# A change to a kernel

A Trainium2 kernel in raw Bass. Each change is traced through the code before it is run; then its result is given, and at the end why.

## The inputs

From the reference program:

~~~python
D_MODEL = 1024
BATCH = 1
SEQ = 256
DEPTH = 2
GRID_W = 64
CTX_LEN = 256
N_MIXERS = 4
HEAD_DIM = 64
ATTN_SCALE = HEAD_DIM ** -0.5
ROPE_THETA = 10000.0
NORM_EPS = 1e-6
Q_BLOCK = 128
N_MOD = 6
DA_HEADS = D_MODEL // (2 * HEAD_DIM)
NA_HEADS = D_MODEL // HEAD_DIM
NA_ROWS_MAX = 8
NA_COLS = 16
LRU_WIDTH = D_MODEL
LRU_BLOCK = 256
LRU_BLOCKS = LRU_WIDTH // LRU_BLOCK
LRU_CONV = 4
LRU_C = 8.0
GQA_Q_HEADS = D_MODEL // HEAD_DIM
GQA_KV_HEADS = GQA_Q_HEADS // 4
D_FF = 4 * D_MODEL
N_FOX = 6
N_DSA = 5
N_SB = 5
N_IDX_HEADS = 8
IDX_DIM = 64
TOPK_MAX = 256
N_MEM = 256
N_CA_HEADS = 4
CA_HEAD_DIM = 128
D_FF_2 = 2816
N_BRANCH = 3
HALF_STEP = 0.5
FGATE_BIAS_OFFSET = 3.0
FOX_W = N_FOX * HEAD_DIM
DSA_W = N_DSA * HEAD_DIM
SB_W = N_SB * HEAD_DIM
CA_W = N_CA_HEADS * CA_HEAD_DIM
IN_SPLITS = (3 * FOX_W, N_FOX, 3 * DSA_W, N_IDX_HEADS * IDX_DIM, IDX_DIM, N_IDX_HEADS, 3 * SB_W, N_BRANCH * D_MODEL)
_drawn_inputs = setup_inputs
def setup_inputs(seed=0):
    out = dict(first_inputs(seed))
    for name, value in second_inputs(seed + 1).items():
        if name != "x":
            out[name + "_2"] = value
    return out
def setup_inputs(seed=0):
    import zlib
    import numpy as np
    out = dict(_drawn_inputs(seed))
    spreads = {}
    factors = {'norm1_g': 6.374,
     'norm2_g': 3.005,
     'a_q_norm_g': 8.0,
     'a_k_norm_g': 8.0,
     'a_lambda_q1': 4.54,
     'a_lambda_k1': 5.833,
     'a_lambda_q2': 4.504,
     'a_lambda_k2': 5.464,
     'a_subln_g': 5.749,
     'b_q_norm_g': 8.0,
     'b_k_norm_g': 8.0,
     'b_rpb': 8.0,
     'ffn1_norm_2': 4.157,
     'mix_norm_2': 2.883,
     'b_fgate_2': 49.704,
     'ca_norm_2': 8.0,
     'mem_norm_2': 8.0,
     'ffn2_norm_2': 5.457,
     'final_norm_2': 7.895}
    for name, (base, spread) in spreads.items():
        noise = np.random.default_rng([zlib.crc32(name.encode()), seed]).standard_normal(out[name].shape)
        drawn = base * np.exp(spread * noise) if base else spread * noise
        out[name] = jnp.asarray(drawn.astype(out[name].dtype))
    for name, factor in factors.items():
        out[name] = (out[name] * factor).astype(out[name].dtype)
    return out
~~~

## The kernel

This version passes the check below. Parts that the changes do not touch are left out, as marked.

~~~python
import math
from contextlib import ExitStack
import numpy as np
import concourse.bass as bass
from concourse import mybir
F32 = mybir.dt.float32
F32R = mybir.dt.float32r
I32 = mybir.dt.int32
ALU = mybir.AluOpType
ACT = mybir.ActivationFunctionType
P = 128
D = 1024
KT = D // P
S = 256
CTX = slice(0, S)
LAT = slice(S, 2 * S)
ALL = slice(0, 2 * S)
DEPTH = 2
HEAD = 64
GRID_W = 64
FF1 = 4 * D
FF2 = 2816
N_MOD = 6
# ... lines 24 to 31 left out
NA_COLS, NA_ROWS_MAX = 16, 8
RPB_R, RPB_C = 2 * NA_ROWS_MAX - 1, 2 * NA_COLS - 1
N_FOX, N_DSA, N_SB, N_IDX = 6, 5, 5, 8
# ... lines 35 to 50 left out
RING = 3
SPLIT = 2
SLOT = 2048
# ... lines 54 to 69 left out
    parts = []
    def put(name, a):
        full = np.zeros((P, a.shape[1]), np.float32)
# ... lines 73 to 118 left out
        self.banks, self.full, self.free = banks, full, free
        self.n, self.emptied, self.where = 0, 0, {}
    def take(self, key):
        assert key not in self.where, key
# ... lines 123 to 127 left out
    def nth(self, key):
        return self.where[key] + 1
    def bank(self, key):
        t = self.where[key]
        assert t == self.emptied, (key, t, self.emptied)
        self.emptied += 1
        return self.banks[t % BANKS]
# ... lines 135 to 137 left out
    def more(self, sem, n=1):
        self.count[sem.name] = self.count.get(sem.name, 0) + n
        return self.count[sem.name]
def units(kind):
    if kind == "diff":
        return [(h, t, 512 if t >= 2 else 256) for h in range(DA_HEADS) for t in (2, 3, 0, 1)]
    if kind == "mem":
        return [(h, t, 256) for h in range(CA_HEADS) for t in range(2)]
    return [(h, t, P * (t + 1)) for h in range(N_FOX + N_DSA) for t in range(2)]
# ... lines 147 to 150 left out
def stick_step(i, lag):
# ... lines 152 to 158 stand in the diff
    return n if QK_MOD <= n <= LATER_MOD else None
# ... lines 160 to 162 left out
def program(nc, I, out):
    ctx = ExitStack()
    with ctx:
        start = (nc.sbuf_base + 31) // 32 * 32
        here, where = [start], {}
        ctx.enter_context(nc.sbuf_tensor("arena", [P, ARENA // 4], F32))
        def over(name, shape, at, dt=F32):
# ... lines 170 to 177 left out
        def sem(name):
            sems[name] = ctx.enter_context(nc.semaphore(name))
            return sems[name]
        XT = place("XT", [P, KT, 2 * S])
        HTh = place("HTh", [P, KT, 2 * S], F32R)
        HTl = place("HTl", [P, KT, 2 * S], F32R)
        HTf = over("HTf", [P, KT, 2 * S], where["HTh"])
        Oa = over("Oa", [P, KT, 2 * S], where["HTl"])
        BIG = place("BIG", [P, 14336])
# ... lines 187 to 190 left out
        ring = place("ring", [P, RING, SLOT])
        Wh = place("Wh", [P, SPLIT, SLOT], F32R)
        Wl = place("Wl", [P, SPLIT, SLOT], F32R)
        con = place("con", [P, PACK.shape[1]])
        cols = place("cols", [P, N_ROWS])
        MOD = place("MOD", [P, DEPTH, N_MOD * KT, 2])
# ... lines 197 to 204 left out
        T1, T2 = T12[:, 0, :], T12[:, 1, :]
# ... lines 206 to 209 left out
        TMP = place("TMP", [P, 2, 512])
# ... lines 211 to 221 left out
        fg = place("fg", [P, 2, N_FOX])
        fga = place("fga", [P, 2, N_FOX])
        def squares(k):
            return Pb[:, k, :] if k < 6 else Lb[:, k - 6, :]
        def C(name):
            a, n = CONST[name]
            return con[:, a:a + n]
        def big(at, tiles, width):
            return BIG[:, at:at + tiles * width].rearrange("p (t n) -> p t n", n=width)
# ... lines 231 to 241 left out
        bias = [BIG[:, 2048:4096], BIG[:, 12288:14336], HTf[:, 4:8, :], Oa[:, 4:8, :]]
        bias = [(x if c < 2 else x.rearrange("p a b -> p (a b)")).rearrange("p (t h k) -> p t h k", t=2, h=4)
                for c, x in enumerate(bias)]
# ... lines 245 to 253 stand in the diff
        memtok = big(12288, 2, D)
        otok = big(0, 2, D)
        def backward(x):
            return bass.AP(tensor=x.tensor, offset=x.offset + P - 1, ap=[list(x.ap[0]), [P, x.shape[1] // P], [-1, P]])
        def quarter(t, j):
            return t[:, j // 2, j % 2 * S:(j % 2 + 1) * S]
        def bias_rows(c):
            out = []
            for t in range(2):
                for r in range(2):
                    at = 4 * c * RPB_R * RPB_C + (NA_ROWS_MAX - 1 - 2 * t - r) * RPB_C + NA_COLS - 1
# ... lines 265 to 272 left out
        X_AT, MEM_AT = 8, 0
        O_AT = {"fox": 0, "dsa": 3, "sb": 6, "near": 0, "mem": 0}
# ... lines 275 to 277 left out
        a_full, a_free = sem("a_full"), sem("a_free")
        v_full, v_free = sem("v_full"), sem("v_free")
        A, V = Pool(pa, a_full, a_free), Pool(pv, v_full, v_free)
        w_ready = [sem(f"w_ready{i}") for i in range(RING)]
# ... lines 282 to 302 left out
        q_ready = sem("q_ready")
# ... lines 304 to 310 left out
        fb_ready = sem("fb_ready")
        ang_ok = sem("ang_ok")
        rope_ok = sem("rope_ok")
        fe_ready = sem("fe_ready")
# ... lines 315 to 320 stand in the diff
        m_ready = sem("m_ready")
        z_log = sem("z_log")
        z_one = sem("z_one")
        z_exp = sem("z_exp")
        z_att = sem("z_att")
        act_step = sem("act_step")
# ... lines 327 to 337 stand in the diff
        def columns_of_modulation(m):
            layer, n = later_modulation(m)
            return I["w_mod"][layer], n * 256
        def first_weights(i):
# ... lines 342 to 357 left out
            for c in range(FF1 // n + 1):
                if c < FF1 // n:
                    by_columns(I["w_mlp1"][i], c * n, (c + 1) * n)
                if c:
                    by_columns(I["w_mlp2"][i][(c - 1) * n:c * n], 0, D, SLOT // CHUNK)
# ... lines 363 to 379 stand in the diff
            w = I["w_in_2"][l]
            by_columns(w, O_FOX, 3 * FOX_W - 128)
            columns(w, O_DSA - 256, 256)
            for o in (O_DSA, O_SB):
# ... lines 384 to 387 left out
                columns(w, o + 3 * DSA_W - 256, 256)
# ... lines 389 to 400 stand in the diff
            by_columns(I["ca_w_o_2"][l], 0, D, 512)
            ffn_weights(I["ffn2_w_gu_2"][l], I["ffn2_w_down_2"][l])
# ... lines 403 to 407 left out
        raws = [i for i, b in enumerate(blocks) if not b[0]]
        def loaded(i):
# ... lines 410 to 423 stand in the diff
            return cols[:, ROWS[name] + k:ROWS[name] + k + n]
# ... lines 425 to 438 stand in the diff
            return [(q[:, j, :], qcols, "q") for j in range(8)] + [(k[:, j, :], ALL, "k") for j in range(8)]
# ... lines 440 to 447 left out
        for name, key in (("norm1", "norm1_g"), ("norm2", "norm2_g"), ("bmod", "b_mod"), ("ffn1", "ffn1_norm_2"),
                          ("mix", "mix_norm_2"), ("ca", "ca_norm_2"), ("mem", "mem_norm_2"), ("ffn2", "ffn2_norm_2"),
                          ("subln", "a_subln_g")):
            put_rows(name, I[key].rearrange("l (k p) -> (l k) p", p=P))
        put_rows("final", I["final_norm_2"].rearrange("(k p) -> k p", p=P))
        for name, key in (("aq", "a_q_norm_g"), ("ak", "a_k_norm_g"), ("bq", "b_q_norm_g"), ("bk", "b_k_norm_g")):
# ... lines 454 to 462 left out
        def _(pe):
# ... lines 464 to 481 left out
            def split_slot():
                p = state["split"]
                i = state["block"] = splits[p]
                state["split"] += 1
                pe.wait_ge(w_split, 2 * (p + 1))
                return view(Wh[:, p % SPLIT, :], i), view(Wl[:, p % SPLIT, :], i)
            def used(pool, key, block=None):
                done[state["block"] if block is None else block] = (pool.full, pool.nth(key))
# ... lines 490 to 493 left out
            def group3(pool, key, o, pairs, ready=False):
                if pool.taken():
                    pe.wait_ge(pool.free, pool.taken())
                bank = pool.take(key)
                for i, (a, b) in enumerate(pairs):
                    if ready:
                        pe.wait_ge(lo_ready, seen.more(lo_ready))
                    m = passes(o(bank), a, b, i == 0, i == len(pairs) - 1)
                m.then_inc(pool.full, 1)
            def group(pool, key, o, pairs):
                if pool.taken():
                    pe.wait_ge(pool.free, pool.taken())
                bank = pool.take(key)
                for i, (a, b, ready) in enumerate(pairs):
                    if ready is not None:
                        ready()
                    last = i == len(pairs) - 1
                    mm(o(bank), a, b, i == 0, last, pool.full if last else None)
            def ht(cols_):
                return lambda k: (HTh[:, k, cols_], HTl[:, k, cols_])
            def hx(k):
                return quarter(HTh, X_AT + k), quarter(HTl, X_AT + k)
            def quarters(at, rows=lambda k: slice(0, P)):
                return lambda k: (quarter(HTh, at(k))[rows(k), :], quarter(HTl, at(k))[rows(k), :])
# ... lines 518 to 541 left out
            def tokens_major(pool, key, w, toks, n=256, c=0):
                for t, tok in enumerate(toks):
                    if isinstance(tok, tuple):
                        x = [[quarter(y, tok[0] + k)[:, tok[1] * P:(tok[1] + 1) * P] for y in (HTh, HTl)] for k in range(KT)]
                    else:
                        x = [(HTh[:, k, tok], HTl[:, k, tok]) for k in range(KT)]
                    group3(pool, (key, t), lambda b: b[:, 0:n],
                           [(x[k], (w[0][:, k, c:c + n], w[1][:, k, c:c + n])) for k in range(KT)])
                used(pool, (key, len(toks) - 1))
# ... lines 551 to 553 left out
            def norm(key, tcols):
                N = tcols.stop - tcols.start
# ... lines 556 to 643 left out
            def sub(h):
                return slice(h % 2 * HEAD, h % 2 * HEAD + HEAD)
# ... lines 646 to 798 left out
            def section_values(key):
                for n in range(2):
                    tokens_major(A, key + (n,), split_slot(), X_TOKS)
            def rotate(tag, j, x):
                pe.wait_ge(a_free, A.nth((tag, j)))
                group(V, (tag, j, "r"), lambda b: b[:, 0:S], [(C("halves"), x, None)])
            def mixer(l):
# ... lines 806 to 812 left out
                for n in range(2):
                    linear(A, (("iq", l), "qk"), 2 * n, (0, P), hx, S)
                wh, wl = split_slot()
# ... lines 816 to 834 stand in the diff
                        b = V.take(("cum", l))
# ... lines 836 to 846 stand in the diff
                def mix_values(h, t):
                    x, h = (FV, h) if h < N_FOX else (DV, h - N_FOX)
# ... lines 849 to 857 stand in the diff
# ... lines 858 to 864 left out
                    if h is not None:
                        pe.wait_ge(z_one, seen.more(z_one))
# ... lines 867 to 872 left out
                        mm(b[:, S:2 * S], C("later"), l1[:, S:2 * S], True, True, v_full)
# ... lines 874 to 888 stand in the diff
# ... lines 889 to 931 left out
        def _(act):
            seen = Seen()
            steps = [0]
            def step(ins):
                steps[0] += 1
                ins.then_inc(act_step, 1)
                act.wait_ge(act_step, steps[0])
            qn_base = [0]
            prepared = [0]
            def prepare():
# ... lines 942 to 946 left out
                act.wait_ge(w_ready[i % RING], loaded(i))
                if p >= SPLIT:
                    full, value = done[splits[p - SPLIT]]
# ... lines 950 to 956 stand in the diff
                nc.scalar.activation(hi, t, ACT.Copy).then_inc(hi_ready, 1)
# ... lines 958 to 969 left out
            def log_exp_table():
                nc.scalar.preload_act_table_set("natural_log_exp_and_others")
# ... lines 972 to 983 left out
            def norm(key, tcols, root, shift=None, mean=XQ[:, 0, :], split=False, layer=0):
                N = tcols.stop - tcols.start
# ... lines 986 to 995 left out
            def copy(key, dst, src, scale=1.0, func=ACT.Copy):
                act.wait_ge(a_full, A.nth(key))
                b = A.bank(key)
                nc.scalar.activation(dst, src(b), func, scale=scale).then_inc(a_free, 1)
# ... lines 1000 to 1143 left out
            def ffn(l, which):
# ... lines 1145 to 1160 left out
                for n in range(KT):
# ... lines 1162 to 1166 left out
                        scaled(n)
# ... lines 1168 to 1183 stand in the diff
                    b = A.bank(k)
                    if key[0] == "fv":
# ... lines 1186 to 1191 stand in the diff
                norm(("mix", l), LAT, RS, split=True)
                if l == 0:
# ... lines 1194 to 1228 stand in the diff
                        act.wait_ge(v_free, V.nth(("z", l, h)))
# ... lines 1230 to 1232 left out
                        nc.scalar.activation(e, e, ACT.Ln, bias=C("ones")[:, 0:1]).then_inc(z_log, 1)
                    h = stick_step(step_, 5)
# ... lines 1235 to 1246 stand in the diff
                    nc.scalar.activation(quarter(HTh, M_AT[n]), TMP[:, n % 2, 0:S], ACT.Copy).then_inc(m_hi, 1)
# ... lines 1248 to 1296 left out
        def _(dve):
# ... lines 1298 to 1300 left out
            def step(ins):
                steps[0] += 1
                ins.then_inc(dve_step, 1)
                dve.wait_ge(dve_step, steps[0])
            def halves(tcols):
                return [(LAT, 0)] if tcols == LAT else [(CTX, 1), (LAT, 0)]
            def copy_in(key, dst, src, lo=None):
                dve.wait_ge(v_full, V.nth(key))
                b = V.bank(key)
                ins = v.tensor_copy(dst, src(b))
                if lo is not None:
                    step(ins)
                    ins = v.tensor_tensor(lo, src(b), dst.bitcast(F32), ALU.subtract)
                ins.then_inc(v_free, 1)
            prepared = [0]
            def prepare():
                p = prepared[0]
                if p == len(splits):
                    return
                prepared[0] += 1
                i = splits[p]
# ... lines 1322 to 1329 stand in the diff
                v.tensor_tensor(lo, t, hi.bitcast(F32), ALU.subtract).then_inc(lo_ready, 1)
# ... lines 1331 to 1458 left out
            def sub(h):
                return slice(h % 2 * HEAD, h % 2 * HEAD + HEAD)
# ... lines 1461 to 1489 left out
            def rotated(x, m, key, cos, sin):
                step(v.tensor_tensor(T1[0:m, :], x, cos[0:m, :], ALU.mult))
                dve.wait_ge(v_full, V.nth(key))
                b = V.bank(key)
                v.tensor_tensor(T2[0:m, :], b[0:m, 0:S], sin[0:m, :], ALU.mult).then_inc(v_free, 1)
                dve.wait_ge(v_free, V.nth(key))
                v.tensor_tensor(x, T1[0:m, :], T2[0:m, :], ALU.add).then_inc(q_ready, 1)
                dve.wait_ge(q_ready, seen.more(q_ready))
# ... lines 1498 to 1613 left out
            def search(t, part, parts):
                n = P * (t + 1)
                w = work[:, 0:n]
                causal = C("ncausal")[:, t * S:t * S + n]
                if part == 0:
                    step(v.tensor_tensor(w, score[:, t, 0:n], causal, ALU.add))
                for _ in range(TOPK // 8 // parts):
                    step(v.max(top8[:, :], w))
                    step(v.match_replace(w, top8[:, :], w, TAKEN))
                if part == parts - 1:
# ... lines 1624 to 1629 stand in the diff
                    b = V.bank(key)
                    dst = M[:, n, :] if br == 0 else T12[:, n % 2, :]
                    if br == 2 and n >= 2:
                        dve.wait_ge(m_ready, l * KT + n - 1)
                    v.tensor_tensor(dst, b[:, 0:S], G[:, br * KT + n, :], ALU.mult).then_inc(v_free, 1)
                    if br == 1:
                        dve.wait_ge(v_free, V.nth(key))
                        step(v.tensor_tensor(M[:, n, :], M[:, n, :], dst, ALU.add))
# ... lines 1638 to 1644 stand in the diff
                if l == 0:
# ... lines 1646 to 1649 left out
                for t in range(2):
                    dve.wait_ge(a_free, A.nth((("fv", l, 1), t)))
                    ins = v.tensor_tensor(fga[:, t, :], fga[:, t, :], bfg[:, l, :], ALU.add)
                ins.then_inc(fb_ready, 1)
# ... lines 1654 to 1659 stand in the diff
                    v.tensor_scalar(wix[:, t, :], b[:, 0:N_IDX], float(np.float32(N_IDX ** -0.5)),
# ... lines 1661 to 1683 stand in the diff
                        if h == 0:
                            ins = v.tensor_scalar(s, x, wix[:, t, h:h + 1], None, ALU.mult)
                        else:
# ... lines 1687 to 1704 stand in the diff
                        copy_in(("z", l, h), Z[:, h % 3, :], lambda b: b[:, 0:512])
                    h = stick_step(step_, 3)
                    if h is not None:
# ... lines 1708 to 1742 stand in the diff
                    normed_quarters(CTX, lambda k: col("mem", l * KT + k), RM[:, :], MEM_AT, memory_tiles(n))
# ... lines 1744 to 1789 left out
        def _(pool):
# ... lines 1791 to 1807 left out
            for s in range(len(NEAR_STEPS)):
                pool.wait_ge(rr_ready, s + 1)
                for m in range(2):
                    p = Pb[:, s % 3 * 2 + m, :]
                    nc.gpsimd.tensor_scalar(p, p, rr[:, s % 3, m:m + 1], None, ALU.mult).then_inc(pn_ready, 1)
# ... lines 1813 to 1817 left out
            pool.wait_ge(v_free, V.nth((("att", 1), "O", len(NEAR_STEPS) - 1)))
# ... lines 1819 to 1824 stand in the diff
                                            quarter(HTh, M_AT[n]).bitcast(F32), ALU.subtract).then_inc(m_ready, 1)
        @block.sync
        def _(sp):
            sp.dma_start(con[:, 0:P], I["pack"][:, 0:P]).then_inc(ident_in, 16)
            sp.dma_start(rowc[0:KT, 0, :], I["c"].rearrange("l (k p) -> (l k) p", p=P)).then_inc(cond_in, 16)
            sp.dma_start(rowc[KT:2 * KT, 0, :], I["c_ctx"].rearrange("(k p) -> k p", p=P)).then_inc(cond_in, 16)
            for i, (_, tiles, width, parts) in enumerate(blocks):
                if i >= RING:
                    if blocks[i - RING][0]:
                        sp.wait_ge(w_split, 2 * (splits.index(i - RING) + 1))
                    else:
                        full, value = done[i - RING]
# ... lines 1837 to 1843 stand in the diff
_INS = ["x", "c", "ctx", "c_ctx", "norm1_g", "norm2_g", "w_mod", "b_mod", "w_mlp1", "w_mlp2", "a_w_qkv", "a_q_norm_g",
# ... lines 1845 to 1864 left out
~~~

## The check

Each version is built for the chip and then run in the instruction-level simulator with its race detector on. The run must end, and the outputs must be finite and agree with the reference within bounds. A version can fail by a data race, a semaphore race, a deadlock, NaN or inf, wrong values, a read of memory that it has not written, or a refusal by the build. The simulator fills memory that was never written with NaN and refuses most reads of bytes that still belong to an earlier tile.

## Change 1, to the kernel above

~~~diff
--- before.py
+++ after.py
@@ -152,7 +152,17 @@
     h, rest = divmod(i - lag, 2)
     return h if rest == 0 and 0 <= h < N_SB else None
 STICK_STEPS = 2 * (N_SB - 1) + 8
-BRANCH_STEPS = (3, 13)
+STICK_FROM = 2 * N_FOX
+MIX_STEPS = STICK_FROM + STICK_STEPS
+GATE_TILES = 3 * D // P
+LATE_GATES = GATE_TILES - 4
+def gate_tile(i):
+    if i < STICK_FROM:
+        return i
+    j = STICK_FROM + (i - STICK_FROM) // 2
+    return j if (i - STICK_FROM) % 2 == 0 and j < LATE_GATES else None
+def search_part(i):
+    return divmod(i, 4) if i < 8 else None
 def modulation_step(i):
     places = (0, 1, 3, 5, 6)
     n = QK_MOD + i // 8 * 5 + (places.index(i % 8) if i % 8 in places else -99)
@@ -245,9 +255,9 @@
         FQ, FK, FV = big(0, 3, S), big(768, 3, S), big(1536, 2, FOX_W)
         DQ, DK, DV = big(2304, 3, S), big(3072, 3, S), big(3840, 2, DSA_W)
         IQ, IK = big(4480, 4, S), big(5504, 1, S)
-        cumh, cum = big(4480, 6, S)[0:N_FOX], T1[0:N_FOX, :]
         SQb, SK, SV = big(6016, 3, S), big(6784, 3, S), big(7552, 2, SB_W)
-        G = big(8192, 24, S)
+        G = big(8192, GATE_TILES, S)
+        cumh, cum = G[0:N_FOX, GATE_TILES - N_FOX:, :], T1[0:N_FOX, :]
         Z, ZL = big(4480, 3, 512), big(0, 4, 512)
         M = G[:, 0:KT, :]
         CQ, CK, CV = big(2304, 4, S), big(3328, 4, S), big(4352, 2, CA_W)
@@ -315,6 +325,8 @@
         f_ready = sem("f_ready")
         ix_used = sem("ix_used")
         ch_ready = sem("ch_ready")
+        g_ready = sem("g_ready")
+        z_dif = sem("z_dif")
         silu_ready = sem("silu_ready")
         log_ready = sem("log_ready")
         m_hi = sem("m_hi")
@@ -327,11 +339,12 @@
         dve_step = sem("dve_step")
         out_done = sem("out_done")
         blocks = []
+        WHOLE = slice(0, P)
         def block_of(tiles, width, *parts, split=True):
             blocks.append((split, tiles, width, parts))
         def columns(w, c0, n, split=True):
             tiles = w.shape[0] // P
-            block_of(tiles, n, (0, tiles, 0, n, P, w[:, c0:c0 + n].rearrange("(t p) n -> p t n", p=P)), split=split)
+            block_of(tiles, n, (0, tiles, 0, n, WHOLE, w[:, c0:c0 + n].rearrange("(t p) n -> p t n", p=P)), split=split)
         def by_columns(w, c0, c1, n=256, split=True):
             for c in range(c0, c1, n):
                 columns(w, c, n, split)
@@ -363,17 +376,17 @@
         def ffn_weights(gu, down):
             w = gu.rearrange("(t p) (s n) -> p t s n", p=P, s=2)
             for j in range(FF2 // P):
-                block_of(KT, 256, *[(0, KT, s * P, P, P, w[:, :, s, j * P:(j + 1) * P]) for s in range(2)])
+                block_of(KT, 256, *[(0, KT, s * P, P, WHOLE, w[:, :, s, j * P:(j + 1) * P]) for s in range(2)])
             half = FF2 // 2
             for n in range(KT):
                 for r in range(2):
                     columns(down[r * half:(r + 1) * half], n * P, P)
-        def head_out(w, heads):
+        def head_out(w, heads, last=slice(0, HEAD)):
             full = heads // 2
             for c in range(0, D, 512):
-                parts = [(0, full, 0, 512, P, w[0:full * P, c:c + 512].rearrange("(t p) n -> p t n", p=P))]
+                parts = [(0, full, 0, 512, WHOLE, w[0:full * P, c:c + 512].rearrange("(t p) n -> p t n", p=P))]
                 if heads % 2:
-                    parts.append((full, 1, 0, 512, HEAD, w[full * P:, c:c + 512].rearrange("(t p) n -> p t n", p=HEAD)))
+                    parts.append((full, 1, 0, 512, last, w[full * P:, c:c + 512].rearrange("(t p) n -> p t n", p=HEAD)))
                 block_of((heads + 1) // 2, 512, *parts)
         def second_weights(l):
             ffn_weights(I["ffn1_w_gu_2"][l], I["ffn1_w_down_2"][l])
@@ -389,12 +402,12 @@
                 if o == O_DSA:
                     by_columns(w, O_IQ, O_IK)
                     ik = w[:, O_IK:O_IW + N_IDX].rearrange("(t p) n -> p t n", p=P)
-                    block_of(KT, P + N_IDX, (0, KT, 0, HEAD, P, ik[:, :, 0:HEAD]),
-                             (0, KT, HEAD, HEAD + N_IDX, P, ik))
+                    block_of(KT, P + N_IDX, (0, KT, 0, HEAD, WHOLE, ik[:, :, 0:HEAD]),
+                             (0, KT, HEAD, HEAD + N_IDX, WHOLE, ik))
             by_columns(w, O_GATE, O_GATE + 3 * D)
             head_out(I["w_fox_out_2"][l], N_FOX)
             head_out(I["w_dsa_out_2"][l], N_DSA)
-            head_out(I["w_sb_out_2"][l], N_SB)
+            head_out(I["w_sb_out_2"][l], N_SB, slice(HEAD, P))
             by_columns(I["w_out_2"][l], 0, D)
             by_columns(I["ca_w_kv_2"][l], 0, 2 * CA_W)
             by_columns(I["ca_w_q_2"][l], 0, CA_W)
@@ -410,14 +423,14 @@
             return 16 * sum(len(blocks[j][3]) for j in range(i % RING, i + 1, RING))
         def halves_of(i):
             _, tiles, width, parts = blocks[i]
-            rows = [P] * tiles
+            rows = [WHOLE] * tiles
             for t0, n, _, _, r, _ in parts:
                 rows[t0:t0 + n] = [r] * n
             out = []
             for a, b in ((0, (tiles + 1) // 2), ((tiles + 1) // 2, tiles)):
-                whole = [t for t in range(a, b) if rows[t] == P]
-                runs = [(P, whole[0] * width, (whole[-1] + 1) * width)] if whole else []
-                out.append(runs + [(rows[t], t * width, (t + 1) * width) for t in range(a, b) if rows[t] < P])
+                whole = [t for t in range(a, b) if rows[t] == WHOLE]
+                runs = [(WHOLE, whole[0] * width, (whole[-1] + 1) * width)] if whole else []
+                out.append(runs + [(rows[t], t * width, (t + 1) * width) for t in range(a, b) if rows[t] != WHOLE])
             return out
         done = {}
         def col(name, k, n=1):
@@ -425,14 +438,18 @@
         def pair_tiles(dq, dk):
             return [(dq, 0), (dq, 1), (dq, 2), (dk, 0), (dk, 1), (dk, 2)]
         def rotations(l):
-            return ([((("dsa", l), "qk"), j, x[:, t, :]) for j, (x, t) in enumerate(pair_tiles(DQ, DK))]
-                    + [((("iq", l), "qk"), j, IQ[:, j, :]) for j in range(4)] + [(("ik", l), 0, IK[:, 0, :])])
+            return ([((("iq", l), "qk"), j, IQ[:, j, :]) for j in range(4)] + [(("ik", l), 0, IK[:, 0, :])]
+                    + [((("dsa", l), "qk"), j, x[:, t, :]) for j, (x, t) in enumerate(pair_tiles(DQ, DK))])
         def memory_tiles(n):
             return range(min(3 * n, KT), min(3 * n + 3, KT))
         def index_steps(n):
             if n < 2:
                 return [(0, 4 * n + h) for h in range(4)]
-            return [(1, 2 * (n - 2) + h) for h in range(2)] if n < 2 + N_IDX // 2 else []
+            return [(1, h) for h in ((0, 1, 2, 3), (4, 5), (6, 7))[n - 2]]
+        def stick_place(h):
+            if h == N_SB - 1:
+                return slice(HEAD, P), O_AT["dsa"] + N_DSA // 2
+            return slice(h % 2 * HEAD, h % 2 * HEAD + HEAD), O_AT["sb"] + h // 2
         def qk_tiles(i):
             q, k = (Qa, Ka) if i == 0 else (Qn, Ka)
             qcols = ALL if i == 0 else LAT
@@ -816,19 +833,14 @@
                 group3(A, (("ik", l), 0), lambda b: b[:, 0:S], [((wh[:, k, 0:P], wl[:, k, 0:P]), hx(k)) for k in range(KT)])
                 tokens_major(V, ("iw", l), (wh, wl), X_TOKS, N_IDX, P)
                 turns = rotations(l)
-                for j, offsets in enumerate(((0, P), (0, HEAD), (0, P))):
-                    linear(A, (("sb", l), "qk"), 2 * j, offsets, hx, S)
-                    for key, n, x in turns[4 * j:4 * j + 4]:
-                        rotate(key, n, x)
-                section_values(("sv", l))
-                pe.wait_ge(q_ready, seen.more(q_ready, len(turns)))
-                for n in range(12):
-                    linear(A, ("g", l), 2 * n, (0, P), hx, S)
+                def index(n):
                     for t, h in index_steps(n):
                         nk = P * (t + 1)
                         group(A, ("ix", l, t, h), lambda b: b[:, 0:nk],
                               [(IQ[sub(h), h // 2, t * P:(t + 1) * P], IK[sub(h), 0, 0:nk], None)])
-                    if n == 6:
+                for j, offsets in enumerate(((0, P), (0, HEAD), (0, P))):
+                    linear(A, (("sb", l), "qk"), 2 * j, offsets, hx, S)
+                    if j == 0:
                         pe.wait_ge(f_ready, seen.more(f_ready))
                         if V.taken():
                             pe.wait_ge(v_free, V.taken())
@@ -836,11 +848,27 @@
                         mm(b[0:N_FOX, 0:P], fg[:, 0, :], C("upto"), True, True)
                         mm(b[0:N_FOX, P:S], fg[:, 0, :], C("ones")[:, 0:P], True, False)
                         mm(b[0:N_FOX, P:S], fg[:, 1, :], C("upto"), False, True, v_full)
+                    for key, n, x in turns[4 * j:4 * j + 4]:
+                        rotate(key, n, x)
+                pe.wait_ge(q_ready, seen.more(q_ready, 5))
+                index(0)
+                for n in range(2):
+                    tokens_major(A, ("sv", l, n), split_slot(), X_TOKS)
+                    index(1 + n)
+                pe.wait_ge(q_ready, seen.more(q_ready, len(turns) - 5))
                 pe.wait_ge(ch_ready, seen.more(ch_ready))
+                gate_weights = []
+                def gate(j):
+                    if j % 2 == 0:
+                        gate_weights[:] = split_slot()
+                    wh, wl = gate_weights
+                    c = j % 2 * P
+                    group3(A, (("g", l), j), lambda b: b[:, 0:S], [((wh[:, k, c:c + P], wl[:, k, c:c + P]), hx(k)) for k in range(KT)])
+                    if j % 2:
+                        used(A, (("g", l), j))
                 def fox_scores(h, t, n, m):
                     q = slice(t * P, (t + 1) * P)
                     return [(FQ[sub(h), h // 2, q], FK[sub(h), h // 2, 0:n]),
-                            (cumh[:, h, q], C("ones")[0:N_FOX, 0:n]),
                             (C("minus")[0:N_FOX, :], cumh[:, h, 0:n])]
                 def mix_scores(h, t, n, m):
                     return fox_scores(h, t, n, m) if h < N_FOX else plain_scores(DQ, DK)(h - N_FOX, t, n, m)
@@ -849,9 +877,14 @@
                     return x[:, t, h * HEAD:(h + 1) * HEAD]
                 def branch(br, columns_):
                     at, heads = ((O_AT["fox"], N_FOX), (O_AT["dsa"], N_DSA), (O_AT["sb"], N_SB))[br]
-                    rows = lambda k: slice(0, P if 2 * k + 2 <= heads else HEAD)
+                    if br == 2:
+                        rows = lambda k: slice(0, P) if k < 2 else stick_place(N_SB - 1)[0]
+                        tile = lambda k: at + k if k < 2 else stick_place(N_SB - 1)[1]
+                    else:
+                        rows = lambda k: slice(0, P if 2 * k + 2 <= heads else HEAD)
+                        tile = lambda k: at + k
                     for c in columns_:
-                        linear(V, ("br", l, br), 4 * c, (0, P, 2 * P, 3 * P), quarters(lambda k: at + k, rows), S, False, rows)
+                        linear(V, ("br", l, br), 4 * c, (0, P, 2 * P, 3 * P), quarters(tile, rows), S, False, rows)
                 def stick(step_):
                     h = stick_step(step_, 0)
                     if h is not None:
@@ -874,15 +907,22 @@
                     h = stick_step(step_, 7)
                     if h is not None:
                         pe.wait_ge(z_att, seen.more(z_att))
-                        group(V, ("zo", l, h), lambda b: b[sub(h), 0:S],
+                        r = stick_place(h)[0]
+                        group(V, ("zo", l, h), lambda b: b[r, 0:S],
                               [(SV[:, t, h * HEAD:(h + 1) * HEAD], TMP[:, h % 2, t * S:(t + 1) * S], None) for t in range(2)])
-                    if step_ in BRANCH_STEPS:
-                        pe.wait_ge(v_free, V.nth((("mix", l, "att"), "O", 2 * N_FOX - 1)))
-                        branch(0, [BRANCH_STEPS.index(step_)])
+                def beside(i):
+                    if i < 2:
+                        index(3 + i)
+                    stick(i - STICK_FROM)
+                    if gate_tile(i) is not None:
+                        gate(gate_tile(i))
                 attention(("mix", l, "att"), "mix", units("mix"), mix_scores, mix_values, HEAD,
-                          lambda h: sub(h if h < N_FOX else h - N_FOX), lambda i: stick(i - 2 * N_FOX))
-                for step_ in range(2 * N_DSA + 3, STICK_STEPS):
-                    stick(step_)
+                          lambda h: sub(h if h < N_FOX else h - N_FOX), beside)
+                for i in range(len(units("mix")) + 3, MIX_STEPS):
+                    beside(i)
+                for j in range(LATE_GATES, GATE_TILES):
+                    gate(j)
+                branch(0, range(2))
                 branch(1, range(2))
                 pe.wait_ge(v_free, V.nth(("zo", l, N_SB - 1)))
                 branch(2, range(2))
@@ -950,7 +990,7 @@
                     act.wait_ge(full, value)
                 for runs in halves_of(i):
                     for rows, a, b in runs:
-                        ins = nc.scalar.activation(Wh[0:rows, p % SPLIT, a:b], ring[0:rows, i % RING, a:b], ACT.Copy)
+                        ins = nc.scalar.activation(Wh[rows, p % SPLIT, a:b], ring[rows, i % RING, a:b], ACT.Copy)
                     ins.then_inc(w_hi, 1)
             def rounded(hi, t):
                 act.wait_ge(t_ready, seen.more(t_ready))
@@ -1168,16 +1208,26 @@
                     prepare()
                 log_exp_table()
                 square(KT - 1, LAT, ((tag, "dn"), KT - 1))
+            def index(l, n):
+                for t, h in index_steps(n):
+                    nk = P * (t + 1)
+                    i = h + t * N_IDX
+                    act.wait_ge(a_full, A.nth(("ix", l, t, h)))
+                    b = A.bank(("ix", l, t, h))
+                    if i >= 2:
+                        act.wait_ge(ix_used, l * 2 * N_IDX + i - 1)
+                    nc.scalar.activation(TMP[:, i % 2, 0:nk], b[:, 0:nk], ACT.Relu).then_inc(a_free, 1)
             def pairs_of(key, dst, scale=lambda j: 1.0, func=ACT.Copy):
                 for j, x in enumerate(dst):
                     copy((key, j), x, lambda b: b[:, 0:S], scale(j), func)
                     if j % 2:
                         prepare()
-            def section_values(key, dst, cut_):
+            def section_values(key, dst, cut_, after=lambda n: None):
                 n = dst.shape[2] - 256
                 for t in range(2):
                     copy((key + (0,), t), dst[:, t, 0:256], lambda b: b[:, 0:256])
                 prepare()
+                after(0)
                 for t in range(2):
                     k = (key + (1,), t)
                     act.wait_ge(a_full, A.nth(k))
@@ -1186,6 +1236,7 @@
                         nc.scalar.activation(fga[:, t, :], b[:, cut_ + n:cut_ + n + N_FOX], ACT.Copy)
                     nc.scalar.activation(dst[:, t, 256:], b[:, cut_:cut_ + n], ACT.Copy).then_inc(a_free, 1)
                 prepare()
+                after(1)
             def section(tag, q, k):
                 pairs_of((tag, "qk"), [x[:, t, :] for x, t in pair_tiles(q, k)], lambda j: SCALE if j < 3 else 1.0)
             def mixer(l):
@@ -1194,35 +1245,21 @@
                     act.wait_ge(ang_ok, seen.more(ang_ok))
                     nc.scalar.activation(C("sin"), C("sin"), ACT.Sin).then_inc(rope_ok, 1)
                     nc.scalar.activation(C("cos"), C("cos"), ACT.Sin).then_inc(rope_ok, 1)
+                    log_exp_table()
                 pairs_of(("fqk", l), [x[:, j, :] for x in (FQ, FK) for j in range(3)], lambda j: SCALE if j < 3 else 1.0)
                 section_values(("fv", l), FV, 256 - N_FOX - 128)
                 section(("dsa", l), DQ, DK)
+                act.wait_ge(fb_ready, seen.more(fb_ready))
+                step(nc.scalar.activation(fg[:, :, :], fga[:, :, :], ACT.Abs))
+                step(nc.scalar.activation(fg[:, :, :], fg[:, :, :], ACT.Exp, scale=-1.0))
+                nc.scalar.activation(fg[:, :, :], fg[:, :, :], ACT.Ln, bias=C("ones")[:, 0:1]).then_inc(fe_ready, 1)
                 section_values(("dv", l), DV, 256 - HEAD)
                 pairs_of((("iq", l), "qk"), [IQ[:, j, :] for j in range(4)])
                 copy((("ik", l), 0), IK[:, 0, :], lambda b: b[:, 0:S])
                 prepare()
                 section(("sb", l), SQb, SK)
-                section_values(("sv", l), SV, 256 - HEAD)
-                log_exp_table()
-                act.wait_ge(fb_ready, seen.more(fb_ready))
-                step(nc.scalar.activation(fg[:, :, :], fga[:, :, :], ACT.Abs))
-                step(nc.scalar.activation(fg[:, :, :], fg[:, :, :], ACT.Exp, scale=-1.0))
-                nc.scalar.activation(fg[:, :, :], fg[:, :, :], ACT.Ln, bias=C("ones")[:, 0:1]).then_inc(fe_ready, 1)
-                seen_ix = l * 2 * N_IDX
-                i = 0
-                for n in range(12):
-                    for j in (2 * n, 2 * n + 1):
-                        copy((("g", l), j), G[:, j, :], lambda b: b[:, 0:S], 1.0, ACT.Sigmoid)
-                    prepare()
-                    for t, h in index_steps(n):
-                        nk = P * (t + 1)
-                        act.wait_ge(a_full, A.nth(("ix", l, t, h)))
-                        b = A.bank(("ix", l, t, h))
-                        if i >= 2:
-                            act.wait_ge(ix_used, seen_ix + i - 1)
-                        nc.scalar.activation(TMP[:, i % 2, 0:nk], b[:, 0:nk], ACT.Relu).then_inc(a_free, 1)
-                        i += 1
-                log_exp_table()
+                index(l, 0)
+                section_values(("sv", l), SV, 256 - HEAD, lambda n: index(l, 1 + n))
                 def stick(step_):
                     h = stick_step(step_, 1)
                     if h is not None:
@@ -1235,12 +1272,30 @@
                     if h is not None:
                         act.wait_ge(v_free, V.nth(("za", l, h)))
                         nc.scalar.activation(TMP[:, h % 2, :], ZL[:, h % 4, :], ACT.Exp).then_inc(z_exp, 1)
-                    if step_ - 1 in BRANCH_STEPS:
+                def beside(i):
+                    if i < 2:
+                        index(l, 3 + i)
+                    stick(i - STICK_FROM)
+                    j = gate_tile(i)
+                    if j is not None:
+                        copy((("g", l), j), G[:, j, :], lambda b: b[:, 0:S])
+                        if j % 2:
+                            prepare()
+                def opened(a, b):
+                    act.wait_ge(a_free, A.nth((("g", l), b - 1)))
+                    nc.scalar.activation(G[:, a:b, :], G[:, a:b, :], ACT.Sigmoid).then_inc(g_ready, 1)
+                attention(("mix", l, "att"), "mix", units("mix"), after=beside)
+                for i in range(len(units("mix")) + 2, MIX_STEPS):
+                    beside(i)
+                opened(0, KT)
+                for j in range(LATE_GATES, GATE_TILES):
+                    copy((("g", l), j), G[:, j, :], lambda b: b[:, 0:S], 1.0, ACT.Sigmoid)
+                    if j % 2:
                         prepare()
-                attention(("mix", l, "att"), "mix", units("mix"), after=lambda i: stick(i - 2 * N_FOX))
-                for step_ in range(2 * N_DSA + 2, STICK_STEPS):
-                    stick(step_)
-                for c in range(2):
+                    if j == LATE_GATES + 1:
+                        opened(KT, 2 * KT)
+                opened(2 * KT, LATE_GATES)
+                for _ in range(4):
                     prepare()
                 for n in range(KT):
                     act.wait_ge(t_ready, seen.more(t_ready))
@@ -1322,8 +1377,8 @@
                 for half, runs in enumerate(halves_of(i)):
                     dve.wait_ge(w_hi, 2 * p + half + 1)
                     for rows, a, b in runs:
-                        ins = v.tensor_tensor(Wl[0:rows, p % SPLIT, a:b], ring[0:rows, i % RING, a:b],
-                                              Wh[0:rows, p % SPLIT, a:b].bitcast(F32), ALU.subtract)
+                        ins = v.tensor_tensor(Wl[rows, p % SPLIT, a:b], ring[rows, i % RING, a:b],
+                                              Wh[rows, p % SPLIT, a:b].bitcast(F32), ALU.subtract)
                     ins.then_inc(w_split, 1)
             def rest(hi, lo, t):
                 dve.wait_ge(hi_ready, seen.more(hi_ready))
@@ -1624,6 +1679,7 @@
                     step(v.tensor_scalar(w, w, 0.5 * (NEG + TAKEN), NEG, ALU.is_gt, ALU.mult))
                     step(v.tensor_tensor(nkeep[:, t, 0:n], w, causal, ALU.min))
             def merge(l, br, blocks_=range(2)):
+                dve.wait_ge(g_ready, 3 * l + br + 1)
                 for n in [4 * c + j for c in blocks_ for j in range(4)]:
                     key = (("br", l, br), n)
                     dve.wait_ge(v_full, V.nth(key))
@@ -1638,7 +1694,7 @@
                     if br == 2:
                         dve.wait_ge(v_free, V.nth(key))
                         v.tensor_tensor(TMP[:, n % 2, 0:S], M[:, n, :], dst, ALU.add).then_inc(t_ready, 1)
-                    if br and n % 4 == 3:
+                    if n % 4 == 3:
                         prepare()
             def mixer(l):
                 norm(("mix", l), "mix", l * KT)
@@ -1654,6 +1710,9 @@
                 dve.wait_ge(fb_ready, seen.more(fb_ready))
                 for _ in range(1 + 5 + 2):
                     prepare()
+                dve.wait_ge(fe_ready, seen.more(fe_ready))
+                v.scalar_tensor_tensor(fg[:, :, :], fga[:, :, :], 0.0, fg[:, :, :], ALU.min, ALU.subtract)\
+                 .then_inc(f_ready, 1)
                 for t in range(2):
                     dve.wait_ge(v_full, V.nth((("iw", l), t)))
                     b = V.bank((("iw", l), t))
@@ -1661,23 +1720,9 @@
                                     float(np.float32(HEAD ** -0.5)), ALU.mult, ALU.mult).then_inc(v_free, 1)
                 dve.wait_ge(v_free, V.nth((("iw", l), 1)))
                 prepare()
-                if l == 0:
-                    dve.wait_ge(rope_ok, seen.more(rope_ok, 2))
-                turns = rotations(l)
-                for j in range(3):
-                    prepare()
-                    for key, n, x in turns[4 * j:4 * j + 4]:
-                        dve.wait_ge(a_free, A.nth((key, n)))
-                        rotated(x, P, (key, n, "r"), C("cos"), C("sin"))
-                for _ in range(2):
-                    prepare()
-                dve.wait_ge(fe_ready, seen.more(fe_ready))
-                v.scalar_tensor_tensor(fg[:, :, :], fga[:, :, :], 0.0, fg[:, :, :], ALU.min, ALU.subtract)\
-                 .then_inc(f_ready, 1)
-                i = 0
-                for n in range(12):
-                    prepare()
+                def index(n):
                     for t, h in index_steps(n):
+                        i = h + t * N_IDX
                         dve.wait_ge(a_free, A.nth(("ix", l, t, h)))
                         x = TMP[:, i % 2, 0:P * (t + 1)]
                         s = score[:, t, 0:P * (t + 1)]
@@ -1687,18 +1732,24 @@
                             ins = v.scalar_tensor_tensor(s, x, wix[:, t, h:h + 1], s, ALU.mult, ALU.add)
                         ins.then_inc(ix_used, 1)
                         dve.wait_ge(ix_used, seen.more(ix_used))
-                        i += 1
-                    if n == 6:
+                if l == 0:
+                    dve.wait_ge(rope_ok, seen.more(rope_ok, 2))
+                turns = rotations(l)
+                for j in range(3):
+                    prepare()
+                    if j == 0:
                         copy_in(("cum", l), cum, lambda b: b[0:N_FOX, 0:S])
                         dve.wait_ge(v_free, V.nth(("cum", l)))
                         for h in range(N_FOX):
                             ins = v.tensor_scalar(cumh[:, h, :], cum, C("ident")[0:N_FOX, h:h + 1], None, ALU.mult)
                         ins.then_inc(ch_ready, 1)
-                    if 2 <= n < 6:
-                        search(0, n - 2, 4)
-                    if 6 <= n < 10:
-                        search(1, n - 6, 4)
-                dve.wait_ge(a_free, A.nth((("g", l), 23)))
+                    for key, n, x in turns[4 * j:4 * j + 4]:
+                        dve.wait_ge(a_free, A.nth((key, n)))
+                        rotated(x, P, (key, n, "r"), C("cos"), C("sin"))
+                index(0)
+                for n in range(2):
+                    prepare()
+                    index(1 + n)
                 def stick(step_):
                     h = stick_step(step_, 0)
                     if h is not None:
@@ -1708,35 +1759,38 @@
                         z, lb = Z[:, h % 3, :], ZL[:, h % 4, :]
                         dve.wait_ge(z_log, seen.more(z_log))
                         step(v.scalar_tensor_tensor(lb, z, 0.0, lb, ALU.min, ALU.subtract))
-                        step(v.tensor_tensor(z, lb, z, ALU.subtract))
-                        v.tensor_tensor(z, z, C("before"), ALU.mult).then_inc(z_one, 1)
+                        v.tensor_tensor(z, lb, z, ALU.subtract).then_inc(z_dif, 1)
                     h = stick_step(step_, 4)
                     if h is not None:
                         dve.wait_ge(v_full, V.nth(("za", l, h)))
                         b = V.bank(("za", l, h))
                         v.tensor_tensor(ZL[:, h % 4, :], b[:, 0:512], ZL[:, h % 4, :], ALU.add).then_inc(v_free, 1)
-                    h = stick_step(step_, 6)
-                    if h is not None:
-                        dve.wait_ge(z_exp, seen.more(z_exp))
-                        w = TMP[:, h % 2, :]
-                        v.tensor_tensor(w, w, C("before"), ALU.mult).then_inc(z_att, 1)
                     h = stick_step(step_, 7)
                     if h is not None:
-                        hi, lo = [quarter(x, O_AT["sb"] + h // 2)[sub(h), :] for x in (HTh, HTl)]
-                        copy_in(("zo", l, h), hi, lambda b: b[sub(h), 0:S], lo)
-                    if step_ in BRANCH_STEPS:
-                        merge(l, 0, [BRANCH_STEPS.index(step_)])
-                    if step_ - 1 in BRANCH_STEPS:
+                        r, j = stick_place(h)
+                        hi, lo = [quarter(x, j)[r, :] for x in (HTh, HTl)]
+                        copy_in(("zo", l, h), hi, lambda b: b[r, 0:S], lo)
+                def beside(i):
+                    if i < 2:
+                        index(3 + i)
+                    if search_part(i) is not None:
+                        search(*search_part(i), 4)
+                    stick(i - STICK_FROM)
+                    j = gate_tile(i - 1) if i else None
+                    if j is not None and j % 2:
                         prepare()
                 def mix_mask(h, t, n):
                     return C("ncausal")[:, t * S:t * S + n] if h < N_FOX else nkeep[:, t, 0:n]
                 def mix_place(h, t):
                     return two_heads(O_AT["fox"])(h, t) if h < N_FOX else two_heads(O_AT["dsa"])(h - N_FOX, t)
-                attention(("mix", l, "att"), "mix", units("mix"), mix_mask, 1.0, mix_place, lambda i: stick(i - 2 * N_FOX))
-                for step_ in range(2 * N_DSA + 3, STICK_STEPS):
-                    stick(step_)
-                merge(l, 1)
-                merge(l, 2)
+                attention(("mix", l, "att"), "mix", units("mix"), mix_mask, 1.0, mix_place, beside)
+                for i in range(len(units("mix")) + 3, MIX_STEPS):
+                    beside(i)
+                for _ in range((GATE_TILES - LATE_GATES) // 2):
+                    prepare()
+                dve.wait_ge(a_free, A.nth((("g", l), GATE_TILES - 1)))
+                for br in range(3):
+                    merge(l, br)
                 dve.wait_ge(m_ready, (l + 1) * KT)
                 for n in range(4):
                     residual(lambda k: (("mo", l), k), 1.0, (2 * n, 2 * n + 1), 2)
@@ -1819,6 +1873,17 @@
             pool.dma_start(posi[:, :], spread(I["positions_2"], [[1, S]])).then_inc(pos_in, 16)
             pool.dma_start(memtok[:, :, :], I["mem_2"][0].rearrange("(t p) d -> p t d", p=P)).then_inc(mem_in, 16)
             for l in range(DEPTH):
+                for step_ in range(STICK_STEPS):
+                    h = stick_step(step_, 3)
+                    if h is not None:
+                        z = Z[:, h % 3, :]
+                        pool.wait_ge(z_dif, l * N_SB + h + 1)
+                        nc.gpsimd.tensor_tensor(z, z, C("before"), ALU.mult).then_inc(z_one, 1)
+                    h = stick_step(step_, 6)
+                    if h is not None:
+                        w = TMP[:, h % 2, :]
+                        pool.wait_ge(z_exp, l * N_SB + h + 1)
+                        nc.gpsimd.tensor_tensor(w, w, C("before"), ALU.mult).then_inc(z_att, 1)
                 for n in range(KT):
                     pool.wait_ge(m_hi, l * KT + n + 1)
                     nc.gpsimd.tensor_tensor(quarter(HTl, M_AT[n]), TMP[:, n % 2, 0:S],
@@ -1837,7 +1902,7 @@
                         sp.wait_ge(full, value)
                 slot = ring[:, i % RING, 0:tiles * width].rearrange("p (t n) -> p t n", n=width)
                 for t0, m, c0, n, rows, src in parts:
-                    sp.dma_start(slot[0:rows, t0:t0 + m, c0:c0 + n], src).then_inc(w_ready[i % RING], 16)
+                    sp.dma_start(slot[rows, t0:t0 + m, c0:c0 + n], src).then_inc(w_ready[i % RING], 16)
             sp.wait_ge(a_free, A.nth(("out", 1, 1)))
             sp.dma_start(out[0].rearrange("(t p) d -> p t d", p=P), otok[:, :, :]).then_inc(out_done, 16)
             sp.wait_ge(out_done, 16)
~~~

### Trace

1. The hunks in order.
- Constants: `STICK_FROM`=12, `MIX_STEPS`=28, `GATE_TILES`=24, `LATE_GATES`=20, `gate_tile`, `search_part`.
- `cumh` moves from BIG 4480 to G tiles 18..23; `cum` stays in T1.
- New semaphores `g_ready` and `z_dif`.
- Weight parts carry row slices; the last sb head's weights sit in rows 64..127.
- `rotations`, `index_steps` and `stick_place` are reordered or new.
- PE: cum moves to sb tile j=0, index moves earlier, gates move into attention, a fox score term goes, and branch 0 comes after the late gates.
- ACT: fg logs move earlier, gates are copied raw, and `opened` applies Sigmoid later.
- DVE: matching moves, search inside attention, and two masks handed to the pool engine.
- Pool: the `z_one` and `z_att` producers. SP: row slices.

2. Row slices. For w_sb_out, parts are `(0, 2, ..., WHOLE)` and `(2, 1, ..., slice(64,128))`. `halves_of` gives tiles 0,1 as one WHOLE run and tile 2 as `(slice(64,128), 1024, 1536)`. DMA, the ACT Wh copy and the DVE Wl subtract all use that slice. Branch 2 uses rows 64..127 for k=2 in both operands, so rows 0..63 are never read.

3. `stick_place(4)` gives rows 64..127 of quarter 3+2=5. DSA head 4 uses rows 0..63 of quarter 5, so the bytes are disjoint. Old quarter 6+2=8 is `X_AT`, which late gates still read. The PSUM rows `b[r, 0:S]` and the destination rows agree. Could the merged tiles `M_AT[n]` hit quarter 5 while branch 2 reads it? The lines defining `M_AT` are left out, so this cannot be decided here.

4. Index order. `index_steps` 0..4 give t=0 heads 0..3, 4..7, then t=1 heads 0..3, 4..5, 6..7. So i = h+8t runs 0..15. ACT at i=2 waits `ix_used` ≥ 16l+1, which is DVE's read of slot 0; at i=15 it waits 16l+14, the read of i=13 in slot 1. PE, ACT and DVE each run index 0, then 1 and 2 around sv, then 3 and 4 at beside 0 and 1. Rotations put the four iq and one ik first, and PE waits 5 `q_ready` before index 0 and the other 6 later: 11 in all.

5. Search. `search_part` gives t=0 at i=0..3 and t=1 at i=4..7. Score t=0 is complete after index 1, and t=1 after index(4) at i=1. DSA masks are first needed at i=12. Both come earlier on DVE with `step` or `ix_used` waits. The places of `score` and `work` are left out.

6. Could PE waiting for `f_ready` at j=0 deadlock? ACT produces `fe_ready` after dsa copies, needing only `fb_ready`. DVE then increments `f_ready` before the iw bank. PE's pending work there is sb tile 0, whose banks ACT can drain. V order is iw, cum, rotations on both PE and DVE, so the `bank` assertion holds. DVE's eight prepares before `fe_ready` need ACT prepares that run without waiting for DVE's `f_ready`. No cycle appears.

7. `cum` is T1[0:6]. After `ch_ready`, the first `rotated` writes T1 with only an `a_free` wait between. Can that write pass the six cumh reads? Both are on the Vector engine. The Trainium skill's VectorE page says the next op does not start until the pipe has emptied, and limits its warning to reads after writes. Here the reads come first, and the earlier instruction has consumed its input. The write of `cum` before its reads has a `v_free` wait. This closes for write-after-read on one in-order queue.

8. `cumh` occupies G tiles 18..23, written before attention. Gate 18 is copied at i=24 (12+(24-12)/2=18), gate 19 at 26, and 20..23 after. Fox scores read cumh at units 0..11. ACT waits `a_full` of gate 18, issued by PE long after those matmuls, which complete in order. The DVE write for layer 1 follows layer 0's merges on the same engine.

9. `fox_scores` loses the cum[q] term. It is constant over k within a softmax row, so normalised weights do not change, provided the hidden attention normalises by row maximum; only the -cum[k] term matters. The fp32 range is ample.

10. Pool masks. DVE increments `z_dif` once per head; pool waits 5l+h+1, multiplies Z in place, and increments `z_one`, which PE awaits. ACT increments `z_exp`; pool waits 5l+h+1 and increments `z_att`. Operands are SBUF, legal for GpSimd. For h=0 the steps are 3 then 6, and h=1 has 5 and 8. The pool waits at step 6 need PE step 4, which needs only `z_one` 1. Z slot 0 is rewritten for h=3 at step 6, after PE's step 4 use. TMP slot 0 is rewritten for h=2 at step 9, after `za` of step 8, itself behind `zo` of step 7 on PE.

11. Gates. `gate` takes one split slot per two tiles: 12 slots. ACT prepares at odd j: 10 in beside, 2 late. DVE uses `gate_tile(i-1)`: the last odd tile 19 is i=27, inside 28, then 2 more. Merge prepares are 6, as before (2+4). ACT runs 4 after, against 2+2 before.

12. `opened(0, 8)` waits `a_free` of gate 7; `opened(8, 16)` gate 15; `opened(16, 20)` gate 19. Each increments `g_ready`, and `merge` waits 3l+br+1. Tiles 20..23 get Sigmoid directly, and DVE waits `a_free` of gate 23. No tile is merged before its sigmoid.

13. The removed PE wait for fox O unit 11 before branch 0: unit 11's O ends about i=14. Every later V take waits `v_free` for `V.taken()`, and stick and dsa units to i=27 take many banks, so the value has been passed. `branch(1)` now has eight more takes ahead of it.

14. ZL overlays FQ, FK, FV (0..2048). Slots start at i=13, 15, 17, 19, the same offsets as before, after fox scores; slot 3 (FV) is at 19, past unit 11's values.

15. Weighing: no printed line yields a failure. The riskiest accesses are gate 18 over cumh, closed by `a_full` behind PE order, and the T1 overwrite, closed by the Vector engine's order. Residual risk lies in left-out places (`M_AT`, `work`). The forecast is that the version passes.

Verdict before the run: it passes the check (chance of passing: 66 in 100).

### Result

The version failed with a data race.

~~~text
RaceCondition: Single-core race (core 0)
WRITE(T12_72) without proper synchronization with prior op READ(T12_72) which is DVE instruction #1657, but this WRITE is only synchronized with DVE instructions through #1651.
Prior Instruction I-27523 : DVE TensorScalarPtr out=[dt.float32@BIG_54_set+14080:[[14336, 6], [1, 256]]] in=[dt.float32@T12_72_set:[[512, 6], [1, 256]], dt.float32@con_62_set+5:[[2949, 6], [1, 1]]] op0=AluOpType.mult reverse0=False op1=AluOpType.bypass reverse1=False apply_transpose=False is_tensor_scalar_addr=False is_scalar_tensor_tensor=False is_tensor_tensor_scan=False negate_second_output=False  update:S[ch_ready]++1
Current Instruction I-27525 : DVE TensorTensor wait:S[a_free]>=340 out=[dt.float32@T12_72_set:[[512, 128], [1, 256]]] in=[dt.float32@BIG_54_set+4480:[[14336, 128], [1, 256]], dt.float32@con_62_set+1024:[[2949, 128], [1, 256]]] op=AluOpType.mult  update:S[dve_step]++1
~~~

## Trying a fix

The message names two DVE instructions. The prior one reads `T12_72` partitions 0..5, writes BIG from 14080, which is G tile 23, and updates `ch_ready`: it is the last of the six `cumh` multiplies, #1657. The current one is the first multiply of `rotated`, which writes `T1` from `IQ` at BIG 4480 after `a_free` >= 340. The DVE is synchronized with itself only through #1651, so none of the six reads of `cum` is known complete. The added `if j == 0` block put them directly before `rotated`. Step 7 saw this pair and closed it by queue order, which the check does not accept. A repair can supply a DVE wait that covers the last read. `ch_ready` already marks it, so a wait after the increment suffices and keeps `cum` in `T1`; no other printed place shows this slip.

~~~diff
--- before.py
+++ after.py
@@ -1744,4 +1744,5 @@
                             ins = v.tensor_scalar(cumh[:, h, :], cum, C("ident")[0:N_FOX, h:h + 1], None, ALU.mult)
                         ins.then_inc(ch_ready, 1)
+                        dve.wait_ge(ch_ready, seen.more(ch_ready))
                     for key, n, x in turns[4 * j:4 * j + 4]:
                         dve.wait_ge(a_free, A.nth((key, n)))
~~~

The DVE now waits for `ch_ready` 1 in layer 0 and 2 in layer 1, each raised by its own preceding multiply, so the reads of `cum` end before `rotated` writes `T1` and no deadlock can arise. The PE keeps its own count. The first stop may have hidden a later fault: the left-out places of `M_AT` and `work` could collide with quarter 5 or with attention. The printed counts of gates, masks and `g_ready` agree. Chance of passing: 72 in 100.

The patched version passed the check.

The run confirms that the DVE's wait on `ch_ready` ends the race, and that no count or left-out place named in the forecast fails; it was not run on a chip. The patch cures the ordering and keeps the whole change. The printed code shows no other place to mend.

## Why change 1 failed

For these two DVE instructions the message shows the rule: the later write needs a wait or an explicit drain covering the earlier read. Before the change the block came after the rotations, and `search(1, n - 6, 4)` followed it with `step` waits before `merge` reused `T12`. Chip harm is unclear (not run): the Trainium skill's VectorE page reports stale data for same-engine reads after writes, and this pair is a write after a read.

The trace in hindsight. Step 7 found the exact pair and closed it wrongly: "This closes for write-after-read on one in-order queue." It assumed that queue order plus the drain amounts to completion. It also took a warning about reads after writes as permission for a write after a read, which does not follow. The same page says that a next op which is not held starts earlier, and that the drain is not a data-visibility fence.

The printed code showed what the checker wants. `rotated` ends with an add that reads `T1`, then `dve.wait_ge(q_ready, seen.more(q_ready))` before the next call rewrites `T1`: a write after a read on the same engine, guarded by a wait. The moved block increments `ch_ready`, but in the printed lines of the failing version only PE waits on it.

Step 15 repeated the error as "closed by the Vector engine's order". Step 8 used the same argument for layer 1's `cumh` write after layer 0's merges. There a wait does stand: `dve.wait_ge(v_free, V.nth(("cum", l)))` in layer 1 also counts the `v_free` increments of layer 0's merge reads.

Step 13 ends with a false count that did not bear on the failure. The eight takes of branch 0 stood ahead of `branch(1)` before the change too, four at each of the two `BRANCH_STEPS`, so `branch(1)` has no more takes ahead of it now.

To carry over. When a block of compute instructions that reads a scratch tile moves next to a same-engine compute write of that tile, look for an explicit drain of the engine or a wait that covers the last read's completion, on its own increment or on that of a later compute instruction of the engine; between such compute instructions queue order, or a wait on another engine's increment that does not itself follow that read, does not satisfy this checker.
